# A change to a kernel

A Trainium2 kernel in Tile. Each change is traced through the code before it is run; then its result is given, and at the end why.

## The inputs

From the reference program:

~~~python
D_MODEL = 1024
BATCH = 1
SEQ = 512
DEPTH = 2
CTX_LEN = 256
GRID_W = 64
EPS = 1e-6
BRANCH_W = 512
N_BRANCH = 3
CONV_K = 4
DK_A = 128
H_A = BRANCH_W // DK_A
W_A = H_A * DK_A
CHUNK = 64
W_B = BRANCH_W
NB_B = 8
BW_B = W_B // NB_B
RGLRU_C = 8.0
DH_C = 128
H_C = BRANCH_W // DH_C
W_C = H_C * DH_C
WIN_R = 8
WIN_C = 16
QCB = 16
KCB = 32
ROPE_BASE = 10000.0
SPLIT_SIZES = (3 * W_A, W_A, 2 * H_A, 2 * H_A, W_B, W_B, 3 * W_C, W_C, N_BRANCH * D_MODEL)
N_IN = sum(SPLIT_SIZES)
kernel_name = "hybrid_gdn_rglru_natten_prefix_trunk"
_drawn_inputs = setup_inputs
def setup_inputs(seed: int = 0) -> dict:
    key = jax.random.key(seed)
    ks = jax.random.split(key, 24)
    f32 = jnp.float32
    def nrm(k, shape, s):
        return jax.random.normal(k, shape, f32) * s
    dt = jnp.exp(jax.random.uniform(ks[11], (DEPTH, 2, H_A), f32, math.log(1e-3), math.log(1e-1)))
    lam_a = jax.random.uniform(ks[19], (DEPTH, 2, W_B), f32, 0.9, 0.999) ** (1.0 / RGLRU_C)
    return {
        "x": nrm(ks[0], (BATCH, SEQ, D_MODEL), 1.0),
        "c": nrm(ks[1], (BATCH, D_MODEL), 1.0),
        "ctx": nrm(ks[2], (BATCH, CTX_LEN, D_MODEL), 1.0),
        "c_ctx": nrm(ks[3], (D_MODEL,), 1.0),
        "w_mod": nrm(ks[4], (DEPTH, D_MODEL, 3 * D_MODEL), 0.5 * D_MODEL ** -0.5),
        "b_mod": nrm(ks[5], (DEPTH, 3 * D_MODEL), 0.02),
        "g_pre": 1.0 + nrm(ks[6], (DEPTH, D_MODEL), 0.02),
        "g_post": 1.0 + nrm(ks[7], (DEPTH, D_MODEL), 0.02),
        "w_in": nrm(ks[8], (DEPTH, D_MODEL, N_IN), D_MODEL ** -0.5),
        "conv_a": nrm(ks[9], (DEPTH, CONV_K, 3 * W_A), CONV_K ** -0.5),
        "a_log": jnp.log(jax.random.uniform(ks[10], (DEPTH, 2, H_A), f32, 1.0, 16.0)),
        "dt_bias": dt + jnp.log(-jnp.expm1(-dt)),
        "onorm_a": 1.0 + nrm(ks[12], (DEPTH, DK_A), 0.02),
        "conv_b": nrm(ks[13], (DEPTH, CONV_K, W_B), CONV_K ** -0.5),
        "conv_b_bias": nrm(ks[14], (DEPTH, W_B), 0.02),
        "lru_wa": nrm(ks[15], (DEPTH, 2, NB_B, BW_B, BW_B), BW_B ** -0.5),
        "lru_ba": nrm(ks[16], (DEPTH, 2, W_B), 0.02),
        "lru_wx": nrm(ks[17], (DEPTH, 2, NB_B, BW_B, BW_B), BW_B ** -0.5),
        "lru_bx": nrm(ks[18], (DEPTH, 2, W_B), 0.02),
        "lru_lam": jnp.log(lam_a) - jnp.log1p(-lam_a),
        "rpb": nrm(ks[20], (DEPTH, H_C, 2 * WIN_R - 1, 2 * WIN_C - 1), 0.02),
        "w_branch": nrm(ks[21], (DEPTH, N_BRANCH, BRANCH_W, D_MODEL), BRANCH_W ** -0.5),
        "w_out": nrm(ks[22], (DEPTH, D_MODEL, D_MODEL), D_MODEL ** -0.5),
    }
def setup_inputs(seed=0):
    import zlib
    import numpy as np
    out = dict(_drawn_inputs(seed))
    spreads = {}
    factors = {'g_pre': 5.693,
     'g_post': 6.897,
     'a_log': 2.768,
     'onorm_a': 8.0,
     'lru_ba': 8.0,
     'lru_bx': 8.0,
     'rpb': 34.112}
    for name, (base, spread) in spreads.items():
        noise = np.random.default_rng([zlib.crc32(name.encode()), seed]).standard_normal(out[name].shape)
        drawn = base * np.exp(spread * noise) if base else spread * noise
        out[name] = __import__('jax').numpy.asarray(drawn.astype(out[name].dtype))
    for name, factor in factors.items():
        out[name] = (out[name] * factor).astype(out[name].dtype)
    return out
~~~

## The kernel

This version passes the check below. Parts that the changes do not touch are left out, as marked.

~~~python
import math
from contextlib import ExitStack
import numpy as np
import concourse.bass as bass
import concourse.tile as tile
from concourse import mybir
F32 = mybir.dt.float32
F16 = mybir.dt.float16
F32R = mybir.dt.float32r
I32 = mybir.dt.int32
AF = mybir.ActivationFunctionType
OP = mybir.AluOpType
PSUM = bass.MemoryType.PSUM
P = 128
D = 1024
KD = D // P
SEQ = 512
CTX = 256
NT = SEQ + CTX
LT = SEQ // P
TT = NT // P
DEPTH = 2
EPS = 1e-6
NH = 4
GAP = 2
FETCH = 2.0
ORDERED = {mybir.EngineType.PE}
LAT = 0.2
SLACK = -0.2
FINE = ("k", "q", "v", "g")
SH = 16.0
SW = 128.0
UN = 1.0 / (SH * SW)
ORDER_F = (4, 5, 0, 1, 2, 3)
ORDER_R = (5, 4, 3, 2, 1, 0)
NEG = -1.0e30
RGLRU_C = 8.0
ATT = 1.0 / math.sqrt(128.0)
class Task:
    def __init__(self, gen, rank, at):
        self.gen, self.rank, self.at, self.gate, self.done = gen, rank, at, None, False
class Flow:
    def __init__(self):
        self.now, self.tasks = 0.0, []
        self.free, self.ready, self.used = {}, {}, {}
        self.banks, self.kept, self.wire = [None] * 5, set(), 0.0
    def spawn(self, gen, rank, delay=0.0):
        t = Task(gen, rank, self.now + delay)
        self.tasks.append(t)
        return t
    def run(self):
        while self.tasks:
            best = None
            for t in self.tasks:
                if t.gate is not None:
                    if not t.gate():
                        continue
                    t.gate, t.at = None, max(t.at, self.now)
                key = (0, t.rank, t.at) if t.at <= self.now else (1, t.at, t.rank)
                if best is None or key < best[0]:
                    best = (key, t)
            t = best[1]
            self.now = max(self.now, t.at)
            try:
                w = next(t.gen)
            except StopIteration:
                t.done = True
                self.tasks.remove(t)
                continue
            if callable(w):
                t.gate = w
            else:
                t.at = self.now + max(w, 0.0)
    def note(self, eng, op, args, kw):
        aps = [x for x in list(args) + list(kw.values()) if isinstance(x, bass.AP)]
        ins = aps[1:]
        n = max(math.prod(x.shape[1:]) for x in aps)
        start = max([self.free.get(eng, 0.0)] + [self.ready.get(x.name, 0.0) for x in ins])
        if eng == "act":
            us = n / 1200.0 + 0.09 + 0.09 * sum(isinstance(kw.get(x), bass.AP) for x in ("scale", "bias", "accum_out"))
        elif eng == "pool":
            us = n / 510.0 + 0.1 if op == "tensor_tensor" else n / 1100.0 + 0.12
        else:
            fast = (op == "tensor_scalar" and all(x.space == aps[0].space for x in ins)
                    or all(x.dtype == F16 for x in aps))
            us = n / (1920.0 if fast else 960.0) + 0.07 + 0.06 * sum(x.shape[1:] == (1,) for x in ins)
        end = self.free[eng] = start + us
        self.last = (start, us)
        for x in ins:
            self.used[x.name] = max(self.used.get(x.name, 0.0), end)
        for x in (aps[0], kw.get("accum_out")):
            if x is not None:
                self.ready[x.name] = end + LAT
    def sooner(self, n, src):
        r = self.ready.get(src.name, 0.0)
        return (max(self.free.get("dve", 0.0), r) + n / 960.0 + 0.07
                < max(self.free.get("act", 0.0), r) + n / 1200.0 + 0.09)
    def fetched(self, dst):
        self.wire = max(self.wire, self.now) + 4 * math.prod(dst.shape) / 357e3
        self.ready[dst.name] = self.wire + FETCH
    def product(self, dst, us):
        self.now += us
        self.ready[dst.name] = self.now + LAT
    def until(self, *tiles, slack=SLACK):
        return max(self.ready.get(t.name, 0.0) for t in tiles) - self.now - slack
    def bank_free(self, i):
        t = self.banks[i]
        if t is None:
            return 0.0
        return 1e9 if t in self.kept else self.used.get(t, self.now + 1.5)
    def room(self, n=1):
        while True:
            d = sorted(self.bank_free(i) for i in range(len(self.banks)))[n - 1] - self.now
            if d <= 0:
                return
            yield min(d, 1.0)
    def hold(self, tile_, keep):
        i = min(range(len(self.banks)), key=self.bank_free)
        self.banks[i] = tile_.name
        if keep:
            self.kept.add(tile_.name)
    def drop(self, *tiles):
        self.kept.difference_update(t.name for t in tiles)
class Engine:
    def __init__(self, flow, name, eng):
        self.flow, self.name, self.eng = flow, name, eng
    def __getattr__(self, op):
        real = getattr(self.eng, op)
        def call(*args, **kw):
            self.flow.note(self.name, op, args, kw)
            return real(*args, **kw)
        return call
def ended(*tasks):
    return lambda: all(t.done for t in tasks)
def schedule(l):
    a = lambda hh: [("a", hh, w, u) for w in "kqv" for u in range(2)]
    a0, a1 = a(0), a(1)
    z = [("z", hd) for hd in range(NH)]
    kqv = [[(w, hd) for w in "kqv"] for hd in range(NH)]
    za = [("za", i) for i in range(NH)]
# ... lines 141 to 143 left out
    s += [("g", 2, m) for m in range(KD)] + [za[2], za[3], ("lru",)]
    for j in range(4):
        s += [("xb", j), ("zb", j)]
    s += [("g", 0, m) for m in range(KD)] + [("out",)] + [("g", 1, m) for m in range(KD)]
    return s
def chunk_of(t):
    if t[0] == "a":
        return {"q": 0, "k": 4, "v": 8}[t[2]] + 2 * t[1] + t[3]
    if t[0] == "g":
        return 40 + 8 * t[1] + t[2]
    return {"za": 12, "xb": 16, "zb": 20, "q": 24, "k": 28, "v": 32, "z": 36}[t[0]] + t[1]
def build(tc, A, out):
    nc = tc.nc
    es = ExitStack()
    fl = Flow()
    V, S, G = (Engine(fl, n, e) for n, e in (("dve", nc.vector), ("act", nc.scalar), ("pool", nc.gpsimd)))
    def pool(name, bufs=1, space=None):
        kw = {"space": space} if space is not None else {}
        return es.enter_context(tc.tile_pool(name=name, bufs=bufs, **kw))
    cons = pool("cons")
    lay = pool("lay", 2)
    wp = pool("wp", 2)
    hp = pool("hp")
    yp = pool("yp", 2)
    small = pool("small", 3)
    plat = pool("plat", 2, PSUM)
    pctx = pool("pctx", 1, PSUM)
    pot = pool("pot", 5, PSUM)
    def copy(dst, src_):
        if fl.sooner(math.prod(src_.shape[1:]), src_):
            V.tensor_copy(dst, src_)
        else:
            S.activation(dst, src_, AF.Copy)
    def mm(dst, lhsT, rhs, **kw):
        n = math.prod(rhs.shape[1:])
        nc.tensor.matmul(dst, lhsT, rhs, **kw)
        fl.product(dst, max(n, 64) * (4 if rhs.dtype == F32 else 1) / 2400.0)
    def tp(dst, src_, idt):
        nc.tensor.transpose(dst, src_, idt)
        fl.product(dst, P * (2 if src_.dtype == F32 else 1) / 2400.0)
    def pair_t(name, wide=True):
        return (plat.tile([P, SEQ], F32, tag="lat", name=name),
                pctx.tile([P, CTX], F32, tag="ctx", name=name + "c") if wide else None)
    def pst(name, shape, dt=F32, keep=False):
        t = pot.tile(shape, dt, tag="ot", name=name)
        fl.hold(t, keep)
        return t
    ident = cons.tile([P, P], F32, name="ident")
    cc = cons.tile([P, KD, 2], F32, name="cc")
    sel4 = cons.tile([P, 4], F32, name="sel4")
    def load_first():
        nc.sync.dma_start(ident, A["ident"])
        nc.sync.dma_start(cc, A["cc"])
        nc.sync.dma_start(sel4, A["sel4"])
    ident16 = cons.tile([P, P], F16, name="ident16")
    C = {}
    def load_consts():
        for name, shape, dt in (("cos", [P, LT, P], F32), ("sin", [P, LT, P], F32), ("lm", [P, 2, 2, P], F16),
                                ("lmc", [P, 5, 2, 64], F16), ("bd", [P, P], F16)):
            C[name] = cons.tile(shape, dt, name=name)
            nc.sync.dma_start(C[name], A[name])
        t = wp.tile([P, 5, P], F32, tag="raw", name="tri", bufs=3)
        nc.sync.dma_start(t, A["tri"])
        C["tri"] = cons.tile([P, 5, P], F32R, name="trir")
        return t
    def put_consts(t):
        V.tensor_copy(C["tri"], t)
        C["cum"], C["sgt"], C["ones"] = C["tri"][:, 0:2], C["tri"][:, 2:4], C["tri"][:, 4]
    def rsqrt(dst, v, n, tag):
        y = small.tile([P, n], F32, tag=tag + "y", name=tag + "y")
        hv = small.tile([P, n], F32, tag=tag + "h", name=tag + "h")
        t = small.tile([P, n], F32, tag=tag + "t", name=tag + "t")
        V.tensor_scalar(y.bitcast(I32), v.bitcast(I32), 1, None, op0=OP.arith_shift_right)
        V.tensor_scalar(y.bitcast(I32), y.bitcast(I32), -1, 0x5F3759DF, op0=OP.mult, op1=OP.add)
        V.tensor_scalar(hv, v, -0.5, None, op0=OP.mult)
        for it in range(3):
# ... lines 220 to 225 left out
    def softplus(dst, z, n, tag):
        w = small.tile([P, n], F32, tag=tag + "w", name=tag + "w", bufs=1)
        s = small.tile([P, n], F32, tag=tag + "s", name=tag + "s", bufs=1)
        q = small.tile([P, n], F32, tag=tag + "q", name=tag + "q", bufs=1)
        p = small.tile([P, n], F32, tag=tag + "p", name=tag + "p", bufs=1)
# ... lines 231 to 241 left out
        V.scalar_tensor_tensor(p, p, 1.0, s, op0=OP.add, op1=OP.mult)
        V.tensor_scalar(q, z, 0.0, None, op0=OP.max)
        V.scalar_tensor_tensor(dst, p, 2.0, q, op0=OP.mult, op1=OP.add)
    class Weights:
        def __init__(self):
            self.seq, self.raw, self.pair, self.more, self.n = [], [], [], None, 0
            for l in range(DEPTH):
                for t in schedule(l):
                    if len(t) > 1:
                        self.seq.append((A["w_in"][l, chunk_of(t)], KD, (l,) + t))
                    if t[0] == "g":
                        self.seq.append((A["w_branch"][l, t[1], t[2]], 4, (l, "b") + t[1:]))
        def load(self):
            if self.seq:
                src_, nk, key = self.seq.pop(0)
                raw = wp.tile([P, nk, P], F32, tag="raw", name="raw", bufs=3)
                nc.sync.dma_start(raw, src_)
                fl.fetched(raw)
                self.raw.append((raw, nk, key))
        def split(self, pool_=None):
            if self.raw:
# ... lines 263 to 269 left out
                hi = (pool_ or wp).tile([P, nk, P], F16, tag="whi", name=f"whi_{key[1]}", **kw)
                lo = (pool_ or wp).tile([P, nk, P], F16, tag="wlo", name=f"wlo_{key[1]}", **kw)
                ready = []
                self.pair.append((hi, lo, key, ready))
                step = 4 if key[1] in FINE else KD
                for k in range(0, nk, step):
# ... lines 276 to 278 left out
                    V.scalar_tensor_tensor(lo[:, ks], raw[:, ks], SW, hi[:, ks], op0=OP.mult, op1=OP.subtract)
                ready.append(True)
        def take(self, key):
            yield lambda: self.pair and self.pair[0][3]
            hi, lo, k, _ = self.pair.pop(0)
            assert k == key, (k, key)
            return hi, lo
        def ahead(self):
            self.load()
            fl.spawn(self.split(), 7, 0.3)
        def widen(self, pool_):
            self.more = pool_
            if pool_ is not None:
                self.ahead()
    W = Weights()
    def seg(dst, off, w, ks, nk, xs, a, b, ahead=False):
        hi, lo = w
        for k in ks:
            for n, (wt, part) in enumerate(((hi, 0), (hi, 1), (lo, 0))):
                mm(dst[:, a - off:b - off], wt[:, k, :], xs(part, k, a, b), start=(k == 0 and n == 0),
                   stop=(k == nk - 1 and n == 2))
                if n < 2:
                    yield 0.0
            if ahead and k == 0:
                W.ahead()
            yield 0.0
    def proj(nk, xs, wide, nm, key):
        w = yield from W.take(key)
        o = pair_t(nm, wide)
        yield from seg(o[0], 0, w, range(nk), nk, xs, 0, SEQ, True)
        if wide:
            yield from seg(o[1], SEQ, w, range(nk), nk, xs, SEQ, NT)
        return o
    def both(o):
        return [(p, sl) for p, sl in zip(o, (slice(0, SEQ), slice(SEQ, NT))) if p is not None]
    sc = cons.tile([P, KD, 32], F32, name="sc")
    def mod_rows(l, part, fin, load):
        nxt_ = load(l, part, 0)
        yield
        pm = pst(f"pm{l}_{part}", [P, 512], keep=True)
        for k in range(KD):
            raw = nxt_
            for n in range(2):
                g = 32 * (2 * n + k % 2)
                nc.tensor.matmul(pm[g:g + 32, :], sc[:, k, :], raw[:, n, :], start=k < 2, stop=k >= KD - 2,
                                 tile_position=(0, g))
            fl.product(pm, 0.43)
            if k < KD - 1:
                nxt_ = load(l, part, k + 1)
                yield
        yield from fin(pm)
    def mod_tiles(l, out_):
        out_["cond"] = lay.tile([P, KD, 3], F32, tag="cond", name=f"cond{l}")
        nc.sync.dma_start(out_["cond"], A["cond"][l])
        out_["sa"] = lay.tile([P, KD, 2], F32, tag="sa", name=f"sa{l}")
        out_["sb"] = lay.tile([P, KD, 2], F32, tag="sb", name=f"sb{l}")
    def mod_cols(l, out_, row, k0, n):
        pt = pst(f"pmt{l}", [P, n, 2, 2])
        for j in range(n):
            mm(pt[:, j].rearrange("p a b -> p (a b)"), row[:, j * P:(j + 1) * P], sel4, start=True, stop=True)
        ks = slice(k0, k0 + n)
        bias = out_["cond"][:, ks, 0:2].unsqueeze(3).to_broadcast([P, n, 2, 2])
        t = small.tile([P, 4, 2, 2], F32, tag="modt", name="modt", bufs=1)[:, :n]
        V.tensor_tensor(t, pt, bias, OP.add)
        V.tensor_scalar(out_["sb"][:, ks], t[:, :, 0], SH, None, op0=OP.mult)
        V.tensor_scalar(out_["sa"][:, ks], t[:, :, 1], 1.0, SH, op0=OP.add, op1=OP.mult)
        V.tensor_tensor(out_["sa"][:, ks], out_["sa"][:, ks],
                        out_["cond"][:, ks, 2:3].to_broadcast([P, n, 2]), OP.mult)
    def modulation(l, out_, halves, load, rowt):
        def fin(hf):
            def f(pm):
                row = rowt()
                S.activation(row, pm, AF.Copy)
                fl.drop(pm)
                yield
                mod_cols(l, out_, row, 4 * hf, 4)
            return f
        mod_tiles(l, out_)
        for hf in halves:
            yield from mod_rows(l, hf, fin(hf), load)
    def wload(l, part, k):
        raw = wp.tile([P, 2, 512], F32, tag="raw", name="wm", bufs=3)
        nc.sync.dma_start(raw, A["w_mod"][l, part, k])
        return raw
    def gate_rows(l, pp, out_, rowt):
        row = rowt()
        nc.sync.dma_start(row, A["b_gate"][l])
        def fin(pm):
            V.tensor_tensor(row, pm, row, OP.add)
            fl.drop(pm)
            gg = pp.tile([P, 2, D], F32, name="gg")
            selg = wp.tile([P, 2, 2, P], F32, tag="raw", name="selg", bufs=3)
            nc.sync.dma_start(selg, A["selg"])
            g = A["g_post"]
            gp = wp.tile([P, D], F32, tag="raw", name="gp", bufs=3)
# ... lines 374 to 383 left out
    def tile_rstd(ss, dst, scale, tag):
        v = small.tile([P, 1], F32, tag=tag + "v", name=tag + "v")
        V.tensor_scalar(v, ss, scale, EPS, op0=OP.mult, op1=OP.add)
        rsqrt(dst, v, 1, tag)
    def normed(pp, xt, dst=None):
        jk = pp.tile([P, D], F16, tag="jk", name="jk")
        ss = small.tile([P, 2], F32, tag="nss", name="nss")
        for i, hf in enumerate((slice(0, 512), slice(512, D))):
            S.activation(jk[:, hf], xt[:, hf], AF.Square, accum_out=ss[:, i:i + 1])
        yield fl.until(ss)
        V.tensor_tensor(ss[:, 0:1], ss[:, 0:1], ss[:, 1:2], OP.add)
        r = small.tile([P, 1], F32, tag="nr", name="nr")
        tile_rstd(ss[:, 0:1], r, 1.0 / D, "n")
        sq = dst if dst is not None else pp.tile([P, D], F32, tag="xo", name="sq", bufs=4)
        V.tensor_scalar(sq, xt, r, None, op0=OP.mult)
        return sq
    st = {"h": None, "src": A["xin"]}
    def hx(part, k, a, b):
        return st["h"][:, part, k, a:b]
    def startup(mod, firsts):
        with tc.tile_pool(name="n0", bufs=1) as pp:
            xT = pp.tile([P, KD, NT], F32, name="xT")
            h = st["h"] = hp.tile([P, 2, KD, NT], F16, tag="h", name="h0")
            xts, raws = {}, {}
            def fetch_x(ts):
                for t in ts:
                    xts[t] = pp.tile([P, D], F32, tag="xt", name="xt", bufs=TT)
                    nc.sync.dma_start(xts[t], A["xin"][t * P:(t + 1) * P, :])
                    fl.fetched(xts[t])
            def fetch_mod(q):
                for k in range(0, KD, 2):
                    raw = raws[q, k] = pp.tile([P, 2, 2, 256], F32, tag="wm", name="wm", bufs=12)
                    nc.sync.dma_start(raw, A["w_mod0"][q, k // 2])
                    fl.fetched(raw)
# ... lines 418 to 429 left out
            th = small.tile([P, KD, 2], F32, tag="modt", name="th", bufs=1)
# ... lines 431 to 434 left out
            V.tensor_copy(ident16, ident)
            def tiles_(ts):
                n_ = len(ts)
                ss = pp.tile([P, 4, 2], F32, tag="xss", name="xss", bufs=6)[:, :n_]
                r = pp.tile([P, 4], F32, tag="xr", name="xr", bufs=6)[:, :n_]
                for i, t in enumerate(ts):
                    yield fl.until(xts[t])
                    for n in range(2):
                        jk = pp.tile([P, 512], F16, tag="jk", name="jk")
                        S.activation(jk, xts[t][:, n * 512:(n + 1) * 512], AF.Square, accum_out=ss[:, i, n:n + 1])
                yield fl.until(ss)
                V.tensor_tensor(ss[:, :, 0], ss[:, :, 0], ss[:, :, 1], OP.add)
                V.tensor_scalar(ss[:, :, 0], ss[:, :, 0], 1.0 / D, EPS, op0=OP.mult, op1=OP.add)
                rsqrt(r, ss[:, :, 0], n_, "l4")
                for i, t in enumerate(ts):
                    V.tensor_scalar(xts[t], xts[t], r[:, i:i + 1], None, op0=OP.mult)
                for t in ts:
                    yield fl.until(xts[t])
                    for q in range(2):
                        yield from fl.room()
                        pt = pst("xTp", [P, 4, P])
                        for k in range(4):
                            tp(pt[:, k, :], xts[t][:, (4 * q + k) * P:(4 * q + k + 1) * P], ident)
                        copy(xT[:, 4 * q:4 * q + 4, t * P:(t + 1) * P], pt)
            def quarter(q, before):
                yield before
                yield from fl.room()
                pm = pst("pmq", [P, 256], keep=True)
                for k in range(KD):
                    raw = raws[q, k - k % 2]
                    if k % 2 == 0:
                        yield fl.until(raw)
                    for n in range(2):
                        g = 32 * (2 * n + k % 2)
                        nc.tensor.matmul(pm[g:g + 32, :], sc[:, k, :], raw[:, k % 2, n, :], start=k < 2,
                                         stop=k >= KD - 2, tile_position=(0, g))
                    fl.product(pm, 0.22)
                row = pp.tile([P, 256], F32, tag="row", name="row")
                S.activation(row, pm, AF.Copy)
                fl.drop(pm)
                yield fl.until(row)
                yield from fl.room()
                mod_cols(0, mod, row, 2 * q, 2)
                yield fl.until(mod["sa"])
                for s, sl in enumerate((slice(0, SEQ), slice(SEQ, NT))):
                    if s == 1:
                        pass
                    for k in (2 * q, 2 * q + 1):
                        (V, G)[s].tensor_scalar(xT[:, k, sl], xT[:, k, sl], mod["sa"][:, k, s:s + 1],
                                        mod["sb"][:, k, s:s + 1], op0=OP.mult, op1=OP.add)
                        S.activation(h[:, 0, k, sl], xT[:, k, sl], AF.Copy)
                        V.tensor_tensor(h[:, 1, k, sl], xT[:, k, sl], h[:, 0, k, sl], OP.subtract)
                    ready[q, s] = fl.ready[h.name]
            xt_ = [fl.spawn(tiles_(ts), 1) for ts in ((0,1),(2,3,4,5))]
            ready, begun = {}, set()
            qs, before = [], ended(*xt_)
            for q in range(4):
                qs.append(fl.spawn(quarter(q, before), 2))
                before = ended(qs[-1])
            def splits():
                for _ in range(3):
                    yield fl.until(W.raw[0][0])
                    yield from W.split(pp)
            fl.spawn(splits(), 3)
            ws = []
            for wn in firsts:
                ws.append((yield from W.take(wn)))
            os_ = [pair_t("f0"), (plat.tile([P, SEQ], F32, tag="lat", name="f1"), pst("f1c", [P, CTX], keep=True)),
                   (pst("f2", [P, SEQ], keep=True), pst("f2c", [P, CTX], keep=True))]
            for q in range(4):
                ks = (2 * q, 2 * q + 1)
                for s in range(2):
                    yield lambda: (q, s) in ready
                    yield ready[q, s] - fl.now
                    for w, o in zip(ws, os_):
                        p, sl = both(o)[s]
# ... lines 511 to 516 left out
    def main():
        mod = {}
        first = yield from startup(mod, [(0,) + t for t in schedule(0)[:3]])
        for l in range(DEPTH):
            mod, first = yield from layer(l, mod, first)
    def layer(l, mod, first):
        last = l == DEPTH - 1
        ntok = SEQ if last else NT
        def zview(y, j):
            return y[:, j].rearrange("p a n -> p (a n)").bitcast(F32)
        def silu_gate(o, y, j):
            z = zview(y, j)
            for p, sl in both(o):
                S.activation(z[:, sl], p, AF.Tanh, scale=0.5 * UN)
            yield fl.until(z)
            for p, sl in both(o):
                V.scalar_tensor_tensor(z[:, sl], z[:, sl], 1.0, p, op0=OP.add, op1=OP.mult)
            fl.drop(*[p for p, _ in both(o)])
        def put_y(y, j, y32, scale):
            S.activation(y[:, j, 0, :ntok], y32[:, :ntok], AF.Copy, scale=scale)
            yield fl.until(y)
            V.scalar_tensor_tensor(y[:, j, 1, :ntok], y32[:, :ntok], scale, y[:, j, 0, :ntok],
                                   op0=OP.mult, op1=OP.subtract)
        def conv_in(pp, o, nm, bufs):
            b = pp.tile([P, NT + 8], F32, tag="cbuf", name="cb" + nm, bufs=bufs)
            for a0, a1 in ((0, 2), (2 + SEQ, 4 + SEQ), (4 + NT, 5 + NT)):
                G.memset(b[:, a0:a1], 0.0)
            scale = UN if nm == "b" else 0.5 * UN
            S.activation(b[:, 2:2 + SEQ], o[0], AF.Copy, scale=scale)
            if o[1] is not None:
                S.activation(b[:, 4 + SEQ:4 + NT], o[1], AF.Copy, scale=scale)
            fl.drop(*[p for p, _ in both(o)])
            return b
        def conv4(pp, b, n, wt, j, bias, nm, bufs):
            c = pp.tile([P, NT + 8], F32, tag="cout", name="co" + nm, bufs=bufs)
            S.activation(c[:, :n], b[:, :n], AF.Identity, scale=wt[:, j, 0:1], bias=bias)
            yield fl.until(c)
            for k in range(1, 4):
                V.scalar_tensor_tensor(c[:, :n], b[:, k:k + n], wt[:, j, k:k + 1], c[:, :n],
                                       op0=OP.mult, op1=OP.add)
                yield fl.until(c)
            return c
        def ld(name, shape, src_ap, dt=F32, bufs=2):
            t = lay.tile(shape, dt, tag=name, name=f"{name}{l}", bufs=bufs)
            nc.sync.dma_start(t, src_ap)
            return t
        def bc(name, n):
            a = A[name]
            return bass.AP(tensor=a.tensor, offset=a.offset + l * n, ap=[[0, P], [1, n]])
        cva = ld("cva", [P, 12, 4], A["conv_a"][l])
        wab = ld("wab", [P, KD, 16], A["w_ab"][l], bufs=1)
        alog = ld("alog", [P, 8], bc("a_log", 8))
        dtb = ld("dtb", [P, 8], bc("dt_bias", 8))
        cvb = ld("cvb", [P, 4, 4], A["conv_b"][l])
        cvbb = ld("cvbb", [P, 4], A["conv_b_bias"][l])
        onm = ld("onm", [P, 1], A["onorm_a"][l])
        lam = ld("lam", [P, 8], A["lam"][l])
        lrb = ld("lrb", [P, 16], A["lru_b"][l])
        wah = lay.tile([P, KD, 16], F16, tag="wah", name=f"wah{l}", bufs=1)
        wal = lay.tile([P, KD, 16], F16, tag="wal", name=f"wal{l}", bufs=1)
        gst = lay.tile([P, 2, TT, 2, NH], F32R, tag="gst", name=f"gst{l}")
        egc = lay.tile([P, 2, 2, TT, NH], F32, tag="egc", name=f"egc{l}")
        bst = lay.tile([P, TT, 2, NH], F32, tag="bst", name=f"bst{l}")
        def decays():
            S.activation(wah, wab, AF.Copy, scale=SW)
            yield fl.until(wah)
            V.scalar_tensor_tensor(wal, wab, SW, wah, op0=OP.mult, op1=OP.subtract)
            yield 4.0
            yield from fl.room()
            pab = pst(f"pab{l}", [P, TT, 16])
            for t in range(TT):
                for k in range(KD):
                    for n, (part, wt) in enumerate(((0, wah), (0, wal), (1, wah))):
                        nc.tensor.matmul(pab[:, t, :], hx(part, k, t * P, (t + 1) * P), wt[:, k, :],
                                         start=(k == 0 and n == 0), stop=(k == KD - 1 and n == 2))
                fl.product(pab, 0.25)
            bet = small.tile([P, TT, 8], F32, tag="bet", name="bet", bufs=1)
            S.activation(bet, pab[:, :, 0:8], AF.Exp, scale=-UN)
            zal = small.tile([P, TT, 8], F32, tag="zal", name="zal", bufs=1)
            V.scalar_tensor_tensor(zal, pab[:, :, 8:16], UN, dtb[:, None, :].to_broadcast([P, TT, 8]),
                                   op0=OP.mult, op1=OP.add)
            V.tensor_scalar(bet, bet, 1.0, None, op0=OP.add)
            V.reciprocal(bet, bet)
            gal = small.tile([P, TT, 8], F32, tag="gal", name="gal", bufs=1)
            yield from softplus(gal.rearrange("p a b -> p (a b)"), zal.rearrange("p a b -> p (a b)"), TT * 8, "sp")
            S.activation(alog, alog, AF.Exp)
            yield fl.until(alog)
            V.tensor_scalar(alog, alog, -1.0, None, op0=OP.mult)
            V.tensor_tensor(gal, gal, alog[:, None, :].to_broadcast([P, TT, 8]), OP.mult)
            gh = small.tile([P, TT, 8], F32R, tag="gh", name="gh", bufs=1)
            V.tensor_copy(gh, gal)
            ghf = gh.bitcast(F32)
            V.tensor_tensor(gal, gal, ghf, OP.subtract)
            for dst, s_ in ((gst[:, 0], ghf), (gst[:, 1], gal), (bst, bet)):
                V.tensor_copy(dst[:, 0:2, 0, :], s_[:, 4:6, 0:4])
                V.tensor_copy(dst[:, 2:6, 0, :], s_[:, 0:4, 0:4])
                V.tensor_copy(dst[:, :, 1, :], s_[:, ::-1, 4:8])
            yield fl.until(gst, slack=-12.0)
            yield from fl.room()
            pc = pst("pcol", [P, 2, 2, TT, NH])
            for d in range(2):
                for n, lhs in enumerate((C["cum"][:, d, :], C["ones"])):
                    for i in range(2):
                        mm(pc[:, n, d], lhs, gst[:, i, :, d, :], start=i == 0, stop=i == 1)
            S.activation(egc, pc, AF.Exp)
            yield fl.until(bst, egc)
        cpos = lay.tile([P, 8], F32, tag="cpos", name=f"cpos{l}")
        cneg = lay.tile([P, 8], F32, tag="cneg", name=f"cneg{l}")
        def lru_rates():
            V.tensor_scalar(lrb, lrb, 0.5, None, op0=OP.mult)
            V.tensor_scalar(lam, lam, -1.0, None, op0=OP.mult)
            yield from softplus(cpos, lam, 8, "sp")
            V.tensor_scalar(cneg, cpos, -0.5 * RGLRU_C, None, op0=OP.mult)
            V.tensor_scalar(cpos, cpos, 0.5 * RGLRU_C, None, op0=OP.mult)
        def rg_core(pp, yb, j, lw, b, before):
            xb = yield from conv4(pp, b, NT + GAP, cvb, j, cvbb[:, j:j + 1], "b", 3)
            xh = pp.tile([P, NT + GAP], F16, tag="xh", name="xh")
            xl = pp.tile([P, NT + GAP], F16, tag="xl", name="xl")
# ... lines 635 to 640 left out
            aa = pp.tile([P, 2, NT], F32, tag="aa", name="aa")
            zz = pp.tile([P, 2, NT], F32, tag="zz", name="zz")
            ix = pp.tile([P, 2, NT], F32, tag="ix", name="ix")
            xsegs = ((0, SEQ, 0), (SEQ, NT, SEQ + GAP))
            for d in range(2):
                tr = pp.tile([P, NT], F32, tag="tr", name="tr")
                ti = pp.tile([P, NT], F32, tag="ti", name="ti")
# ... lines 648 to 674 left out
            for d in range(2):
                hh = pp.tile([P, NT], F32, tag=("tr", "ti")[d], name="hh")
# ... lines 677 to 696 left out
        BLK = (0, 8, 24, 32)
        NAT = "p (r n c) -> p r n c"
        ROWS, COLS = "p (r g c) -> p r g c", "p (g r c) -> p r g c"
        attn_bias = [None]
        def attn_block(pp, hd, n, q, kk, vt, y32, z):
            if n != 2:
                attn_bias[0] = pp.tile([P, 512], F32, tag="bias", name="bias")
# ... lines 704 to 711 left out
            pr = pp.tile([P, 512], F32, tag="pr", name="pr", bufs=2)
            sm = small.tile([P, 4], F32, tag="st", name="st")
            V.tensor_tensor_reduce(pr, s, bias, 1.0, -3.0e38, OP.add, OP.max, accum_out=sm[:, 0:1])
            V.tensor_scalar(sm[:, 1:2], sm[:, 0:1], -1.0, None, op0=OP.mult)
            yield fl.until(sm)
# ... lines 717 to 725 left out
            ptt = pp.tile([P, 4, P], F32, tag="ptt", name="ptt", bufs=2)
# ... lines 727 to 734 left out
        def attn_ctx(pp, q, kk, vt, y32, z):
# ... lines 736 to 739 left out
            sm = small.tile([P, 8], F32, tag="st2", name="st2")
            V.tensor_reduce(sm[:, 0:2], s, mybir.AxisListType.X, OP.max)
            V.tensor_scalar(sm[:, 2:4], sm[:, 0:2], -1.0, None, op0=OP.mult)
            yield fl.until(sm)
            pr = pp.tile([P, 2, 256], F32, tag="pr", name="pr", bufs=2)
# ... lines 745 to 758 left out
            ptt = pp.tile([P, 2, 256], F32, tag="ptt", name="ptt", bufs=2)
# ... lines 760 to 766 left out
        def attn_core(pp, yc, hd, q, kk, vv, before):
            yield before
            yield fl.until(vv)
            vt = pp.tile([P, 10, P], F32, tag="vt", name="vt")
# ... lines 771 to 778 left out
            y32 = pp.tile([P, NT], F32, tag="y32", name="y32")
# ... lines 780 to 807 left out
        HALF = [P, 2, P]
        def tok(t_):
            return slice(t_ * P, (t_ + 1) * P)
        def at(t_):
            return lambda u: t_[:, u, :]
        HALVES = (slice(0, 64), slice(64, P))
        def mm2(name, lhs, rhs, more=(), keep=False, n=P):
            o = pst(name, [P, 2, n], keep=keep)
            terms = ((lhs, rhs),) + tuple(more)
            for u in range(2):
                for i, (a, b) in enumerate(terms):
                    mm(o[:, u, :], a(u), b(u), start=i == 0, stop=i == len(terms) - 1)
            return o
        def gdn_prep(gp, which, hl, b, half, state, before):
# ... lines 822 to 826 left out
            th = gp.tile([P, NT + 8], F32, tag="cbuf", name="th", bufs=2)
# ... lines 828 to 844 left out
            dst = half["kt"][:, hl] if which == "k" else gp.tile([P, TT, P], F32, tag="cbuf", name="qt", bufs=2)
            ss = small.tile([P, TT], F32, tag="lss", name="lss")
            r = small.tile([P, TT], F32, tag="lr", name="lr")
            nt = len(tiles)
            tmp = gp.tile([P, LT, P], F32, tag="gm0", name="rope")
# ... lines 850 to 853 left out
            for t, off in tiles:
                jk = small.tile([P, P], F16, tag="jk", name="jk", bufs=1)
# ... lines 856 to 883 left out
        def gdn_half(gp, hh):
            half = {"hh": hh, "preps": [], "reads": []}
            for n in ("qT", "kT"):
                half[n] = gp.tile([P, 2, ntok if n == "qT" else NT], F32, tag=n, name=n)
            for n in ("kt", "vt"):
                half[n] = gp.tile([P, 2, TT, P], F32, tag=n, name=n)
            half["oa"] = gp.tile([P, 2, LT if last else TT, P], F32, tag="oa", name="oa", bufs=2)
            return half
        def gdn_front(gp, half, which, u, o):
            reads = half["reads"]
            if len(reads) > 1:
                yield lambda: "read" in reads[-2]
            b = conv_in(gp, o, "a", 2)
            state = set()
            prev = reads[-1] if reads else {"read"}
            half["preps"].append(fl.spawn(gdn_prep(gp, which, u, b, half, state, lambda: "read" in prev), 1))
            reads.append(state)
            if len(half["preps"]) == 6:
                half["task"] = gdn_chunks(gp, half)
        def gdn_chunks(gp, half):
            oa = half["oa"]
            no = LT if last else TT
            ss = small.tile([P, 2, TT], F32, tag="oss", name="oss")
            V.memset(ss, 1.0)
            half["ss"], half["kk"], half["qk"], half["used"] = ss, {}, {}, 0
            half["left"] = {t: sum(1 + (o.index(t) > 0) for o in (ORDER_F, ORDER_R)) for t in range(no)}
            half["oa_set"] = set()
            half["chains"] = chains = [gdn_direction(gp, half, d) for d in range(2)]
            def finish():
                yield ended(*chains)
                r = small.tile([P, 2, TT], F32, tag="orr", name="orr")
                yield fl.until(ss)
                V.tensor_scalar(ss, ss, 1.0 / P, EPS, op0=OP.mult, op1=OP.add)
                rsqrt(r.rearrange("p a b -> p (a b)"), ss.rearrange("p a b -> p (a b)"), 2 * TT, "on")
                V.tensor_tensor(oa[:, :, :no, :], oa[:, :, :no, :],
                                r[:, :, :no].unsqueeze(3).to_broadcast([P, 2, no, P]), OP.mult)
                yield fl.until(oa)
            return fl.spawn(finish(), 2)
        def gdn_direction(gp, half, d):
# ... lines 923 to 930 left out
            def gtile(tag, bufs=1, dt=F32):
                return gp.tile(HALF, dt, tag=f"{tag}{d}", name=tag, bufs=bufs)
            def want(s):
                return not (last and s < 2)
            def pre():
                yield ended(dcy, *preps[:4])
                for s in range(TT):
# ... lines 938 to 958 left out
                    if fresh:
                        if len(half["kk"]) >= 4:
                            yield lambda: half["used"] >= len(half["kk"]) - 3
                        yield from fl.room(2)
                        pkk = mm2("pkk", kx, kx)
# ... lines 964 to 975 left out
                    if fresh:
                        kk = half["kk"][t_] = gp.tile(HALF, F32, tag="kks", name="kks", bufs=4)
                        S.activation(kk, pkk, AF.Copy)
                        if want(s):
                            if "qks" not in half:
                                half["qks"] = [gp.tile([P, 3, 2, P], F32, tag="cbuf", name="qks", bufs=2)
# ... lines 982 to 984 left out
                    else:
                        half["used"] += 1
                    yield fl.until(aa)
                    G.affine_select(aa, aa, [[0, 2], [-1, P]], OP.not_equal, 1.0, base=0, channel_multiplier=1)
# ... lines 989 to 1001 left out
            def inverse(e):
                def gtile(tag, bufs=1, dt=F16, shape=HALF):
                    return gp.tile(shape, dt, tag=f"{tag}{d}{e}", name=tag, bufs=bufs)
# ... lines 1005 to 1007 left out
                for s in range(e, TT, lanes):
                    yield lambda: done["pre"] > s
                    lh, ll = aheads[s][3:5]
                    Y = gtile("Y", 2)
# ... lines 1012 to 1019 left out
                    X = gtile("X", shape=[P, 2, 2, 64])
                    for hs_ in HALVES:
                        copy(X[hs_], px[hs_, :, None, hs_].to_broadcast([64, 2, 2, 64]))
                    for n in range(5):
# ... lines 1024 to 1031 left out
                        if n < 4:
                            X = gtile("X", shape=[P, 2, 2, 64])
# ... lines 1034 to 1037 left out
                            Y = diag[1]
                            for hs_ in HALVES:
                                copy(Y[hs_, :, hs_], py[hs_, :, hs_])
                        else:
                            X = diag[0]
# ... lines 1043 to 1047 left out
                            Y = gtile("Y", 2)
# ... lines 1049 to 1056 left out
                    X = gtile("X")
                    copy(X, px)
                    py = mm2("py", at(ip), at(Y))
                    Y = gtile("Y", 2)
# ... lines 1061 to 1074 left out
            def add(t_, p, col=None):
# ... lines 1076 to 1091 left out
                if half["left"][t_] == 0:
                    yield fl.until(oa)
                    for u in range(2):
                        jk = small.tile([P, P], F16, tag="jk", name="jk", bufs=1)
# ... lines 1096 to 1151 left out
        def gdn_out(mp, half, ya, u, before):
# ... lines 1153 to 1157 left out
            y32 = mp.tile([P, NT], F32, tag="y32", name="y32")
# ... lines 1159 to 1168 left out
        def out_weights(pp, out_):
            wo = out_["wo"] = pp.tile([P, 2, KD, D], F16, name="wo")
            def load(k):
                raw = wp.tile([P, D], F32, tag="raw", name=f"rwo{l}_{k}", bufs=3)
                nc.sync.dma_start(raw, A["w_out"][l, k])
                return raw
            def put(k, raw):
                S.activation(wo[:, 0, k, :], raw, AF.Copy, scale=SW)
                yield fl.until(wo)
                V.scalar_tensor_tensor(wo[:, 1, k, :], raw, SW, wo[:, 0, k, :], op0=OP.mult, op1=OP.subtract)
# ... lines 1179 to 1186 left out
        def out_tail(pp, t, py, xt, gg, h, nmod, before):
            jk = pp.tile([P, D], F16, tag="jk", name="jk")
            ss = small.tile([P, 2], F32, tag="nss", name="nss")
# ... lines 1190 to 1194 left out
            r = small.tile([P, 1], F32, tag="nr", name="nr")
            tile_rstd(ss[:, 0:1], r, 1.0 / D, "n")
            yield ended(*before[:-1])
            xo = pp.tile([P, D], F32, tag="xo", name="xo", bufs=4)
# ... lines 1199 to 1217 left out
            for q in range(2):
# ... lines 1219 to 1223 left out
                hx_ = pp.tile([P, 4, P], F32, tag="hx", name="hx", bufs=4)
# ... lines 1225 to 1232 left out
        def out_tiles(pp, mg, wo, gg, nmod):
            tails, order = {}, range(LT if last else TT)
            h = None if last else hp.tile([P, 2, KD, NT], F16, tag="h", name=f"h{l + 1}")
            for i, t in enumerate(order):
# ... lines 1237 to 1241 left out
                else:
                    py = [plat.tile([P, 512], F32, tag="lat", name=f"py{hf}") for hf in range(2)]
                xt = pp.tile([P, D], F32, tag="xt", name="xt", bufs=2)
# ... lines 1245 to 1257 left out
        with ExitStack() as layer_:
            gps, ats, rgs, sps = (ExitStack() for _ in range(4))
            gp = gps.enter_context(tc.tile_pool(name=f"gd{l}", bufs=1, side="right", reuse_waits="tile"))
            ap = ats.enter_context(tc.tile_pool(name=f"at{l}", bufs=1, reuse_waits="tile"))
# ... lines 1262 to 1264 left out
            yc = yp.tile([P, 4, 2, NT], F16, tag="y", name=f"yc{l}")
# ... lines 1266 to 1270 left out
            for tkn in schedule(l):
                kind = tkn[0]
                if kind == "merge":
                    yield core
                    ats.close()
                    mp = layer_.enter_context(tc.tile_pool(name=f"mg{l}", bufs=1, reuse_waits="tile"))
                    mg = mp.tile([P, KD, ntok], F32, name="mg")
                    rowt = lambda: mp.tile([P, NT], F32, tag="y32", name="row")[:, :512]
# ... lines 1279 to 1287 left out
                if kind == "out":
# ... lines 1289 to 1292 left out
                    op = layer_.enter_context(tc.tile_pool(name=f"op{l}", bufs=1, side="right", reuse_waits="tile"))
                    side = out_weights(op, nxt)
                    continue
                if kind == "za" and ya is None:
                    ya = yp.tile([P, 4, 2, NT], F16, tag="y", name=f"ya{l}")
# ... lines 1298 to 1302 left out
                if opening:
# ... lines 1304 to 1306 left out
                    ggp = layer_.enter_context(tc.tile_pool(name=f"gg{l}", bufs=1, side="right", reuse_waits="tile"))
                    sp = sps.enter_context(tc.tile_pool(name=f"sp{l}", bufs=1, reuse_waits="tile"))
                    layer_.callback(sps.close)
                    W.widen(sp)
                    rp = rgs.enter_context(tc.tile_pool(name=f"rg{l}", bufs=1, side="right", reuse_waits="tile"))
                    yb = yp.tile([P, 4, 2, NT], F16, tag="y", name=f"yb{l}")
# ... lines 1313 to 1320 left out
                elif kind == "k":
                    qk["k"] = ap.tile([P, NT], F32, tag="kk", name="kk", bufs=2)
# ... lines 1323 to 1325 left out
                elif kind == "q":
                    yield core
                    q = qk["q"] = ap.tile([P, NT], F32, tag="q", name="q")
# ... lines 1329 to 1332 left out
                elif kind == "v":
                    vv = ap.tile([P, NT], F32, tag="vv", name="vv")
# ... lines 1335 to 1337 left out
                elif kind == "xb":
                    lwr = rp.tile([P, 4, P], F32, tag="lw", name="lw")
                    nc.sync.dma_start(lwr, A["lru_w"][l, tkn[1]])
                    lw = [rp.tile([P, 4, P], F16, tag=f"lw{i}", name=f"lw{i}", bufs=2) for i in range(2)]
# ... lines 1342 to 1345 left out
                elif kind == "g":
                    br, m = tkn[1:]
                    t = mp.tile([P, NT], F32, tag="mt", name="mt", bufs=2)
# ... lines 1349 to 1372 left out
            os_ = [pair_t("f0"), (plat.tile([P, SEQ], F32, tag="lat", name="f1"), pst("f1c", [P, CTX], keep=True))]
# ... lines 1374 to 1386 left out
        return nxt, os_
    with tc.manual_schedule(engines=ORDERED):
        fl.spawn(main(), 9)
        fl.run()
    es.close()
_N = np.arange
def _constants():
    f32 = np.float32
    c = {"ident": np.eye(P, dtype=f32)}
    c["sel4"] = np.zeros((P, 4), f32)
    c["selg"] = np.zeros((P, 2, 2, P), f32)
    for s in range(2):
        for n in range(2):
            c["sel4"][64 * n + s, 2 * n + s] = c["sel4"][64 * n + 32 + s, 2 * n + s] = 1.0
            c["selg"][64 * n + s, n, s] = c["selg"][64 * n + 32 + s, n, s] = 1.0
    inv = (f32(10000.0) ** (-_N(32, dtype=f32) / f32(32))).astype(f32)
    pos = _N(SEQ)
    cs, sn = np.zeros((SEQ, P), f32), np.zeros((SEQ, P), f32)
# ... lines 1405 to 1424 left out
def _layout(i):
    a = {k: np.asarray(v) for k, v in i.items()}
    L = DEPTH
# ... lines 1428 to 1476 left out
def kernel(**inputs):
# ... lines 1478 to 1481 left out
    for name, v in _layout(inputs).items():
        arrays[f"in_{name}"] = v
        aps[name] = nc.dram_tensor(f"in_{name}", v.shape, mybir.dt.from_np(v.dtype), kind="ExternalInput").ap()
    out = nc.dram_tensor("out_x", (SEQ, D), F32, kind="ExternalOutput").ap()
# ... lines 1486 to 1490 left out
~~~

## The check

Each version is built for the chip and then run in the instruction-level simulator with its race detector on. The run must end, and the outputs must be finite and agree with the reference within bounds. A version can fail by a data race, a semaphore race, a deadlock, NaN or inf, wrong values, a read of memory that it has not written, or a refusal by the build. The simulator fills memory that was never written with NaN and refuses most reads of bytes that still belong to an earlier tile. Tile gives a tile its slot at its first write; tiles of one tag take their slots in the order in which the code first writes them, while other ready work may be reordered; a deadlock over slots is found when the kernel is built. The race detector takes semaphore waits and drains, with what follows from them, as order. Queue order serves between TensorE's matmuls and transposes, except in the row-tile case below; on another engine it does not order a compute instruction's write after an earlier compute instruction's read, whatever the distance. It also counts as data races, when nothing orders them, two engines on one PSUM bank and 32-partition quadrant, reads included; two matmuls from different row tiles of one tiling mode into one bank and quadrant; and two Pool instructions in which different Q7 cores both read or both write the same 16 partitions, the cores being counted from each operand's start partition. A wait on an engine's compute instruction covers its earlier compute instructions. Most reads of SBUF or PSUM bytes last written under another tensor's name are refused, padding included.

## Change 1, to the kernel above

~~~diff
--- before.py
+++ after.py
@@ -24,7 +24,7 @@
 NH = 4
 GAP = 2
 FETCH = 2.0
-ORDERED = {mybir.EngineType.PE}
+ORDERED = {mybir.EngineType.PE, mybir.EngineType.DVE, mybir.EngineType.Activation, mybir.EngineType.Pool, mybir.EngineType.SP, }
 LAT = 0.2
 SLACK = -0.2
 FINE = ("k", "q", "v", "g")
~~~

### Trace

1. One hunk. `ORDERED` grows from PE alone to PE, DVE, Activation, Pool and SP. Its printed use is `tc.manual_schedule(engines=ORDERED)`. No tile, tag, bank, shape, index or operand changes; only which queues keep the order in which the code emits.

2. Names first. `mybir.EngineType.PE` already resolves. The four others are written on the same enumeration; the Trainium skill uses SP, ACT, POOL and DVE as engine names, but does not state this enumeration's spelling. Nothing printed contradicts the spelling.

3. Can fixed order open a race? Semaphores are still derived from each tile's accesses, and the kernel prints no hand-written wait. Order on a queue is not completion: the Trainium skill warns that a VectorE read after a VectorE write needs a semaphore despite the DRAIN. Those waits come from the dependencies, not from who picked the order, so the data edges remain.

4. The real question is slots. With free queues, a later last read of an old tile could be moved ahead of a blocked first write on the same engine. Now it cannot. A cycle needs a first write at position i waiting for a last use at j > i, with that last use itself, or something before it on its queue, standing behind i or depending on work behind i.

5. Startup, tag "wm": `fetch_mod(q)` makes four tiles, k = 0, 2, 4, 6. If it is called for all four q that is 16 tiles in `bufs=12`. Tiles 1 to 12 cover q = 0, 1, 2; the 13th, the first of q = 3, needs the slot of `raws[0, 0]`. Its last use is the quarter 0 matmul, emitted later, so this is a genuine j > i. SP stops at the 13th DMA and everything behind it stops too.

6. What does quarter 0 need? `yield before` waits for the `tiles_` tasks, so PE holds all x transposes in front of it. These need `xts`, `ident` and VectorE's scaling. `xt` has `bufs=TT`, six slots for six tiles, so x never waits. The pm matmuls need `sc` and q = 0 raws; `mod_cols` comes after the last read of those raws. If the x, ident and cc DMAs precede the 13th wm DMA, SP is released. The call order is in left-out lines 418 to 429, so it cannot be read.

7. Could VectorE sit before the x scaling on something behind that DMA? `splits` begins with `yield fl.until(W.raw[0][0])` at rank 3, while `tiles_` has rank 1; `fl.wire` places transfers one after another. That favours scaling first. The place of `put_consts` is left out. A cycle is possible there, not shown.

8. Tag "raw", `bufs=3`: `ahead()` loads one and spawns one split at 0.3, rank 7, against main's 9. A fourth load may stop SP until a split. The split reads only its own earlier raw and writes whi and wlo. A cycle would need a VectorE instruction in that window fed by a DMA behind the load. `mod_rows` fetches one step ahead and consumes on PE, which was ordered before. The split body is partly left out; no cycle appears in print.

9. Tag "cbuf", two slots: first trip, `reads` is empty; from the third front on, `yield lambda: "read" in reads[-2]` holds `conv_in` until the older buffer's reading is emitted. Each prep also waits on `"read" in prev`. For "kks", four slots, the fifth waits on `half["used"] >= len(half["kk"]) - 3`, that is 1. These gates put last uses ahead of reuse in emission itself.

10. PSUM: "ot" has five slots and `room()` waits on modelled use of the held banks; `keep` and `drop` cover late readers. `used` is set when a reader is emitted, so a bank counted free by use has had a reader emitted. An entry without a reader falls back to `self.now + 1.5`, the weaker spot, but it feeds the already ordered PE. Tag "y" has two slots for yc, ya, yb: the schedule emits `("g", 2, m)`, the readers of yc, before `("xb", j)`, which precedes the fill of yb.

11. Weighing: values, bytes and operands are unchanged, so D is the only serious fault, first at the 13th wm DMA or a fourth raw. The riskiest spot is step 5, closed in the printed part by `ended(*xt_)` and the six xt slots, with the DMA call order unseen. No printed line completes a cycle. A pass is forecast, with deadlock close behind.

Verdict before the run: it passes the check (chance of passing: 53 in 100).

### Result

The version deadlocked.

~~~text
DeadlockException: Deadlock detected!
Tile raw_1590 (needed by I-1591, InstDMACopy from kernel.py::258) is waiting for a slot of tag 'raw' (without tag= or offset=, a tile's tag is its name) of pool 'wp' (bufs=3); all of that tag's slots are held by raw_1286, raw_1392, raw_1472.
Tile cba_1381 (needed by I-1382, InstMemset from kernel.py::131) is waiting for a slot of tag 'cbuf' of pool 'gd0' (bufs=2); all of that tag's slots are held by cba_1196, qt_1355.
Tile 0_z_3c_1388 (needed by I-1439, InstMatmult from kernel.py::179) is waiting for a slot of tag 'ctx' of pool 'pctx' (bufs=1); all of that tag's slots are held by 0_a_0_v_0c_1282.
If the tiles on a line above must be live at the same time, raise bufs= for their tag or give some of them another tag.
  line 1486, in kernel: with tile.TileContext(nc) as tc:
~~~

## Why change 1 failed

Another version passed the same check. Against the failing version (the hunks that bear on the fault; 8 others are left out):

~~~diff
--- before.py
+++ after.py
@@ -24,7 +24,7 @@
 NH = 4
 GAP = 2
 FETCH = 2.0
-ORDERED = {mybir.EngineType.PE, mybir.EngineType.DVE, mybir.EngineType.Activation, mybir.EngineType.Pool, mybir.EngineType.SP, }
+ORDERED = {mybir.EngineType.PE}
 LAT = 0.2
 SLACK = -0.2
 FINE = ("k", "q", "v", "g")
~~~

The message names three stalled first writes. The "raw" DMA for raw_1590 finds its three slots held by raw_1286, raw_1392 and raw_1472. The memset for cba_1381 (`G.memset(b[:, a0:a1], 0.0)` in `conv_in`) finds "cbuf" held by cba_1196 and qt_1355. The matmul into 0_z_3c_1388 finds the one "ctx" slot held by 0_a_0_v_0c_1282.

One link is readable. `conv_in` allocates `b`, memsets it on Pool, and only then copies `o[1]` out of PSUM. So 0_a_0_v_0c, likely that copy's source, stays held while cba_1381 has no slot, and PE stops at the z projection. The rest is likely: with every queue held to emission order, releases of cba_1196, qt_1355 and the raws sit behind instructions that depend on the stalled ones. The ids on that return path are not printed.

The emission order comes from `Flow`'s modelled times, which only guess when an instruction can run. The rule, from the change and the message: an engine in `ORDERED` cannot pass a stalled instruction, so a release emitted behind it is unreachable while the stall lasts, and for good if the stalled instruction itself waits, directly or through other queues, for that release or for other work behind the stall.

The repair's `ORDERED = {mybir.EngineType.PE}` frees the other four queues again, which is the cure. The other 8 hunks are not printed here, but the kernel above, which also passes, differs from the failing version in this line alone.

On a chip. The build stops while the instructions are being ordered, so no program exists and nothing reaches a chip.

The trace in hindsight. Step 9 is where it went wrong: "These gates put last uses ahead of reuse in emission itself." For "cbuf" it followed only `reads`. The "cbuf" tag with `bufs=2` is also filled by `th`, `qt` and `qks`, and the message shows qt_1355 as a holder. No printed line shows that a gate on a read state covers qt's later readers. Listing every `tag="cbuf"` line, then `conv_in`'s order of memset before the PSUM copy and the single "ctx" buffer, would have exposed the printed link of the cross-engine chain. No step visited "ctx".

Step 8 asked about "raw", the right tag, but dropped it with "no cycle appears in print" and did not combine it with the others. Its condition, "A cycle would need a VectorE instruction in that window fed by a DMA behind the load", was too narrow: a split can also sit behind an instruction that waits, through other engines, on another tag's slot. Step 11 ranked the "wm" DMA first; the message does not name that tag, and the kernel above, which passes, has those same 12 buffers. Step 10 treated PE's earlier ordering as reassurance, though PE stops as soon as another fixed queue withholds a release. Step 4 stated the right condition.

To carry over. When a change fixes the emission order of further engines, list for each tag with few slots every tile that shares it, and follow a blocked first write through all fixed queues together, PSUM tags included, to where the slot's last reader is emitted.
